# A change to a kernel

A Trainium2 kernel in raw Bass. Each change is traced through the code before it is run; then its result is given, and at the end why.

## The inputs

From the reference program:

~~~python
D_MODEL = 1024
BATCH = 1
SEQ = 2048
DEPTH = 1
D_G = D_MODEL // 4
N_GROUPS = 5
D_MIX = N_GROUPS * D_G
N_SUB = 4
HEAD_DIM = D_G // N_SUB
CONV_A = 3
CONV_D = 31
CHUNK = 128
POOL_WINDOWS = (2, 4, 8, 16)
MEM_LEN = 256
LN_EPS = 1e-5
DEEPNORM_ALPHA = (2.0 * DEPTH) ** 0.25
DEEPNORM_BETA = (8.0 * DEPTH) ** -0.25
SPLIT_SIZES = (D_G, D_G, D_G, D_G, D_G, D_G, D_G, D_G, D_G, D_MIX)
D_IN = sum(SPLIT_SIZES)
SPLIT_OFFSETS = tuple(int(o) for o in np.cumsum(SPLIT_SIZES)[:-1])
N_META = 16
GRID_W = 64
Q_BLOCK = 128
ROPE_THETA = 10000.0
MLA_HEADS = 4
Q_LORA = 256
KV_LORA = 128
NOPE_DIM = 128
ROPE_DIM = 64
V_DIM = 128
QK_DIM = NOPE_DIM + ROPE_DIM
GQA_HEADS = 4
GQA_KV_HEADS = 2
GQA_DIM = 128
AXIAL_HALF = GQA_DIM // 2
MLA_WIDTH = MLA_HEADS * V_DIM
GQA_WIDTH = GQA_HEADS * GQA_DIM
MIX_WIDTH = MLA_WIDTH + GQA_WIDTH
IN_SPLITS = (Q_LORA, KV_LORA, ROPE_DIM, GQA_HEADS * GQA_DIM, GQA_KV_HEADS * GQA_DIM, GQA_KV_HEADS * GQA_DIM)
IN_COLS = sum(IN_SPLITS)
def setup_inputs(seed=0):
    out = dict(first_inputs(seed))
    for name, value in second_inputs(seed + 1).items():
        if name != "x":
            out[name + "_2"] = value
    return out
def setup_inputs(seed=0):
    import zlib
    import numpy as np
    out = dict(_drawn_inputs(seed))
    spreads = {}
    factors = {'sg_ln_g': 5.808,
     'sg_ln_b': 6.113,
     'sg_b': 3.312,
     'pool_scale': 2.736,
     'cc_dw_b': 3.941,
     'cc_ln_g': 3.944,
     'cc_ln_b': 3.445,
     'g_q_gqa_2': 3.469,
     'g_k_gqa_2': 3.15,
     'b_router_2': 3.089,
     'b_gate_up_2': 8.0,
     'b_down_2': 6.446,
     'ln2_b_2': 2.85}
    for name, (base, spread) in spreads.items():
        noise = np.random.default_rng([zlib.crc32(name.encode()), seed]).standard_normal(out[name].shape)
        drawn = base * np.exp(spread * noise) if base else spread * noise
        out[name] = __import__('jax').numpy.asarray(drawn.astype(out[name].dtype))
    for name, factor in factors.items():
        out[name] = (out[name] * factor).astype(out[name].dtype)
    return out
~~~

## The kernel

This version passes the check below. Parts that the changes do not touch are left out, as marked.

~~~python
import itertools
from contextlib import ExitStack, nullcontext
import numpy as np
import concourse.bass as bass
from concourse import mybir
ALU = mybir.AluOpType
ACT = mybir.ActivationFunctionType
AX = mybir.AxisListType.X
F32 = mybir.dt.float32
F32R = mybir.dt.float32r
I32 = mybir.dt.int32
U32 = mybir.dt.uint32
S = 2048
D = 1024
# ... lines 15 to 19 left out
GT = 52
# ... lines 21 to 25 left out
SQK_M = 192 ** -0.5
SQK_G = 128 ** -0.5
PC_CONVA, PC_DW, PC_DWB, PC_CLG, PC_CLB, PC_PS, PC_GQA, PC_GKV = 0, 6, 68, 70, 72, 74, 76, 78
# ... lines 29 to 37 left out
        at, held = {}, {}
# ... lines 39 to 44 left out
class Steps:
    def __init__(self, nc, name, names, since=None):
        self.sem = since.sem if since else nc.alloc_semaphore(name)
        self.n = since.last if since else 0
# ... lines 49 to 51 left out
    def step(self, *name):
        self.n += 1
        assert self.value[name] == self.n, (name, self.value[name], self.n)
        return self.sem, 1
    def at(self, *name):
        return self.sem, self.value[name]
class Loads:
    def __init__(self, nc, name, since=None):
        self.sem = since.sem if since else nc.alloc_semaphore(name)
        self.n = self.base = since.n if since else 0
# ... lines 62 to 64 left out
    def at(self, n):
        return self.sem, self.base + 16 * n
class Gate:
    def __init__(self, nc):
        self.over = {e: nc.alloc_semaphore(f"over_{e}") for e in ("pe", "dve", "act", "pool", "sp")}
        self.junk = nc.alloc_sbuf_tensor("junk", [128, 16], F32)
# ... lines 71 to 74 left out
def meet(nc, G):
# ... lines 76 to 79 left out
    nc.tensor.sem_inc(G.over["pe"], 1)
    nc.sync.sem_inc(G.over["sp"], 1)
# ... lines 82 to 89 left out
def mixer_stage(nc, A, banks, yTd, ident, eps_ln, ctx):
    M = Stage()
    M.A, M.yTd, M.ident, M.eps = A, yTd, ident, eps_ln
    def sb(name, shape, dt=F32):
        return ctx.enter_context(nc.sbuf_tensor("m_" + name, shape, dt))
# ... lines 95 to 136 left out
    M.ps, M.full = banks.ap, banks.full
# ... lines 138 to 177 left out
    M.bank = banks.turns(proj, (0, 1, 2)) | banks.turns(misc, (3, 4, 5, 6, 7))
    M.v, M.a, M.g = Steps(nc, "steps_vector", v), Steps(nc, "steps_scalar", a), Steps(nc, "steps_pool", g)
    M.const, M.kv = Loads(nc, "m_const"), Loads(nc, "m_kv")
# ... lines 181 to 187 left out
    at = M.place[M.groups[n]]
# ... lines 189 to 205 left out
    sp, A = nc.sync, M.A
# ... lines 207 to 239 left out
    pe, ps, full, bank, v, a, g = nc.tensor, M.ps, M.full, M.bank, M.v, M.a, M.g
    def opened(key):
        b, _, before = bank[key]
# ... lines 243 to 369 left out
def mixer_act(nc, M):
    act, ps, v, a, A = nc.scalar, M.ps, M.v, M.a, M.A
# ... lines 372 to 402 left out
    def weigh(c, m):
# ... lines 404 to 406 left out
        for h in range(4):
            p = ps[M.bank[("s", c, m, h % 2)][0]]
            t = act.activation(M.pe_[:, h, :], p[:, (h // 2) * 256:(h // 2 + 1) * 256], ACT.Exp,
                               bias=nb[:, h:h + 1], scale=0.125, accum_out=sm[:, h:h + 1])
# ... lines 411 to 435 left out
    for c in range(4):
# ... lines 437 to 488 left out
        act.activation(M.tmp[:, 0, :], p[:, :], ACT.Sqrt, bias=M.eps[:], scale=1.0).then_inc(*a.step("var", c))
        for j in range(2):
            p = product("pool", c, j)
            act.activation(M.yT[:, 4 + j, :], p[:, :], ACT.Copy, scale=M.pc[:, PC_PS + j:PC_PS + j + 1]).then_inc(*a.step("pool", c, j))
# ... lines 493 to 497 left out
        for j in range(2):
            act.activation(M.acc[:, j, :], M.acc[:, j, :], ACT.Silu, bias=M.pc[:, PC_CLB + j:PC_CLB + j + 1],
                           scale=M.pc[:, PC_CLG + j:PC_CLG + j + 1]).then_inc(*a.step("silu", c, j))
        split(c, 9)
        act.wait_ge(*v.at("gag", c, 3))
        act.activation(M.st[:, 48:52], M.st[:, 41:48:2], ACT.Sqrt, bias=M.eps[:], scale=1.0).then_inc(*a.step("gsd", c))
# ... lines 504 to 522 left out
    dve, ps, v, a, g = nc.vector, M.ps, M.v, M.a, M.g
# ... lines 524 to 707 left out
def join_stage(nc, A, banks, yTd, h0d, w2r, eps_ln, since, ctx):
    J = Stage()
    J.A, J.yTd, J.h0d, J.w2r, J.eps = A, yTd, h0d, w2r, eps_ln
    def sb(name, shape, dt=F32):
        return ctx.enter_context(nc.sbuf_tensor("j_" + name, shape, dt))
# ... lines 713 to 718 left out
    J.LN = sb("LN", [128, 4, 1024])
# ... lines 720 to 722 left out
    J.ps, J.full = banks.ap, banks.full
# ... lines 724 to 726 left out
    g = [("mul", -1, 1), ("add", -1, 1)]
    for i in range(17):
# ... lines 729 to 738 left out
        g += [("mul", i, 0)] if now else []
        g += [("mul", i - 1, 1), ("add", i - 1, 1)] if back else []
    J.bank = banks.turns([("out", i, n) for i in range(16) for n in range(2)], tuple(range(8)))
    J.v, J.a, J.g = Steps(nc, "", v, since.v), Steps(nc, "", a, since.a), Steps(nc, "", g, since.g)
# ... lines 743 to 750 left out
    sp, A = nc.sync, J.A
# ... lines 752 to 785 left out
    pe, ps, v = nc.tensor, J.ps, J.v
    def opened(i, n):
        b, _, before = J.bank[("out", i, n)]
# ... lines 789 to 815 left out
def join_act(nc, J):
    act, a, v = nc.scalar, J.a, J.v
    for i, n in enumerate(("ln_emb_g_2", "ln_emb_b_2", "ln_g", "ln_b")):
        act.dma_start(J.LN[:, (2, 3, 0, 1)[i], :], bcast(J.A[n], 1024)).then_inc(*J.lnld.more())
# ... lines 820 to 827 left out
    def deviation(i, q):
        z = J.st[0:NM if i < 0 else 128, i % 2, q]
        act.wait_ge(*v.at("ag", i, q))
        act.activation(z[:, 14:15], z[:, 13:14], ACT.Sqrt, bias=J.eps[0:NM if i < 0 else 128, :], scale=1.0).then_inc(*a.step("sd", i, q))
# ... lines 832 to 844 left out
def join_dve(nc, J):
# ... lines 846 to 875 left out
    for i in range(17):
# ... lines 877 to 885 left out
        if i >= 1:
            y = J.x[:, (i - 1) % 3]
            dve.wait_ge(*g.at("mul", i - 1, 0))
            dve.tensor_tensor(y, y, J.LN[:, 1, :], ALU.add).then_inc(*v.step("first", i - 1, 1))
# ... lines 890 to 897 left out
def join_pool(nc, J):
    pool, g, v = nc.gpsimd, J.g, J.v
    pool.wait_ge(J.lnld.sem, J.lnld.n)
    def scale(i, q, x):
        n = NM if i < 0 else 128
        pool.wait_ge(*v.at("ts", i, q))
        pool.tensor_tensor(x, x, J.LN[0:n, 2 * q, :], ALU.mult).then_inc(*g.step("mul", i, q))
        if q:
            pool.wait_ge(*g.at("mul", i, q))
            pool.tensor_tensor(x, x, J.LN[0:n, 3, :], ALU.add).then_inc(*g.step("add", i, q))
    scale(-1, 1, J.h0[0:NM, 1])
    for i in range(17):
        if i < 16:
            scale(i, 0, J.x[:, i % 3])
        if i >= 1:
            scale(i - 1, 1, J.h0[:, (i - 1) % 2])
# ... lines 914 to 917 left out
def project_stage(nc, A, banks, h0d, qTd, kTd, vd, w2r, early, ident, eps_rms, since, ctx):
    P = Stage()
    P.A, P.h0d, P.qTd, P.kTd, P.vd, P.ident, P.eps = A, h0d, qTd, kTd, vd, ident, eps_rms
    def sb(name, shape, dt=F32):
        return ctx.enter_context(nc.sbuf_tensor("p_" + name, shape, dt))
# ... lines 923 to 943 left out
    P.ps, P.full = banks.ap, banks.full
# ... lines 945 to 962 left out
    P.bank = banks.turns(z, (0, 1, 2, 3, 4)) | banks.turns(b, (5, 6, 7))
    P.a, P.v, P.g = Steps(nc, "", a, since.a), Steps(nc, "", v, since.v), Steps(nc, "", g, since.g)
    P.const = Loads(nc, "p_const")
# ... lines 966 to 974 left out
    sp, A = nc.sync, P.A
# ... lines 976 to 1015 left out
    pe, ps, v, a, g, ident = nc.tensor, P.ps, P.v, P.a, P.g, P.ident
    def opened(*key):
        b, _, before = P.bank[key]
# ... lines 1019 to 1110 left out
def project_act(nc, P):
    act, ps, a, v, st = nc.scalar, P.ps, P.a, P.v, P.st
# ... lines 1113 to 1129 left out
    for n, _, r, whole in P.tiles:
        before = None
# ... lines 1132 to 1147 left out
        if whole:
            act.activation(st[0:r, 8:9], st[0:r, 0:1], ACT.Sqrt, bias=P.eps[0:r, :], scale=1.0 / 256).then_inc(*a.step("sd1", n))
        act.activation(st[0:r, 9:16], st[0:r, 1:8], ACT.Sqrt, bias=P.eps[0:r, :], scale=1.0 / 128).then_inc(*a.step("sd", n))
# ... lines 1151 to 1154 left out
        if whole:
            act.activation(P.an[0:r, 0:256], p[0:r, 0:256], ACT.Copy, scale=st[0:r, 16:17]).then_inc(*a.step("aq", n))
        act.activation(P.an[0:r, 256:384], p[0:r, 256:384], ACT.Copy, scale=st[0:r, 17:18]).then_inc(*a.step("ak", n))
# ... lines 1158 to 1160 left out
        for k in range(0 if whole else 2, 3):
            t = act.activation(P.aT[:, k, 0:r], p[:, k * 128:k * 128 + r], ACT.Copy, scale=P.pc[:, k:k + 1])
# ... lines 1163 to 1185 left out
    dve, ps, a, v, g, st = nc.vector, P.ps, P.a, P.v, P.g, P.st
# ... lines 1187 to 1265 left out
    pool, g, v, A = nc.gpsimd, P.g, P.v, P.A
# ... lines 1267 to 1300 left out
class Early:
    def __init__(self, nc):
        with ExitStack() as life:
            def sb(name, shape, dt=F32):
                return life.enter_context(nc.sbuf_tensor("a_" + name, shape, dt))
# ... lines 1306 to 1313 left out
        with ExitStack() as life:
            raw = life.enter_context(nc.sbuf_tensor("r_raw", [128, 2, 8, 512], F32, side="right"))
            life.enter_context(nc.sbuf_tensor("a_front", [128, 26608 // 4], F32))
# ... lines 1317 to 1322 left out
    def rotated(self, nc, ctx):
        self.KR = ctx.enter_context(nc.sbuf_tensor("a_KR", [128, 2, L], F32R, side="right"))
# ... lines 1325 to 1329 left out
        for to, h in ((self.K0, 0), (self.KR, 4)):
            sp.dma_start(to[:, :, 15 * 128:S].bitcast(F32), kTd[:, h, :, 15 * 128:S].rearrange("z p n -> p z n")).then_inc(*on.more())
def attend_stage(nc, A, banks, qTd, kTd, vd, od, ident, early, ctx):
    P = Stage()
    P.A = A
    P.early = early
    P.qTd, P.kTd, P.vd, P.od, P.ident = qTd, kTd, vd, od, ident
    def sb(name, shape, dt=F32):
        return ctx.enter_context(nc.sbuf_tensor("a_" + name, shape, dt))
# ... lines 1339 to 1342 left out
    P.QR = ctx.enter_context(nc.sbuf_tensor("a_QR", [128, 2, S], F32R, side="right"))
# ... lines 1344 to 1346 left out
    P.ps, P.full = banks.ap, banks.full
# ... lines 1348 to 1372 left out
    P.bank = banks.turns(s, (0, 1, 2, 3, 4)) | banks.turns(t, (5, 6)) | banks.turns(o, (7,))
# ... lines 1374 to 1396 left out
    sp, qTd, kTd, vd = nc.sync, P.qTd, P.kTd, P.vd
# ... lines 1398 to 1455 left out
    pe, ps, v, a, ident = nc.tensor, P.ps, P.v, P.a, P.ident
    def opened(*key):
        b, _, before = P.bank[key]
# ... lines 1459 to 1523 left out
def attend_act(nc, P):
    act, ps, v, a = nc.scalar, P.ps, P.v, P.a
    for m in range(P.N + 6):
# ... lines 1527 to 1532 left out
        for what, n, c in by_turns(m):
# ... lines 1534 to 1542 left out
            if what == "s" and n < P.N:
# ... lines 1544 to 1550 left out
                act.activation(P.P[:, n % 2, lo:lo + w], p[:, 0:w], ACT.Exp, bias=P.sc[:, n % 2, 6:7],
                               scale=SQK_M if P.steps[n][0] < 4 else SQK_G,
                               accum_out=P.sc[:, n % 2, 8 + c:9 + c]).then_inc(*a.step("s", n, c))
def attend_dve(nc, P):
    dve, ps, v, a = nc.vector, P.ps, P.v, P.a
# ... lines 1556 to 1604 left out
def route_stage(nc, A, banks, h0d, od, h1d, sumd, tabd, R, W, ident, eps_ln, eps_rms, since, ctx):
    P = Stage()
    P.A, P.h0d, P.od, P.h1d, P.sumd, P.tabd, P.R, P.ident, P.eps_ln, P.eps_rms = A, h0d, od, h1d, sumd, tabd, R, ident, eps_ln, eps_rms
    def sb(name, shape, dt=F32):
        return ctx.enter_context(nc.sbuf_tensor("o_" + name, shape, dt))
# ... lines 1610 to 1616 left out
    P.LN = sb("LN", [128, 2, 1024])
    P.br = sb("br", [128, 32])
    P.erow = sb("erow", [128, 32])
    P.before = sb("before", [128, 128])
# ... lines 1621 to 1643 left out
    P.C = sb("C", [128, 32])
# ... lines 1645 to 1649 left out
    P.ps, P.full = banks.ap, banks.full
# ... lines 1651 to 1659 left out
    for i in range(18):
# ... lines 1661 to 1677 left out
        g += [("mul", i), ("add", i)] if now else []
    b += [("cnt",), ("tab",)]
    v += [("end", k) for k in range(34)]
    P.bank = banks.turns(b, tuple(range(8)))
    P.a, P.v, P.g = Steps(nc, "", a, since.a), Steps(nc, "", v, since.v), Steps(nc, "", g, since.g)
    P.const, P.tab0, P.scat = (Loads(nc, "o_" + n) for n in ("const", "zt", "scatter"))
# ... lines 1684 to 1687 left out
def route_sync(nc, P):
    sp, A, v = nc.sync, P.A, P.v
# ... lines 1690 to 1699 left out
    for d in (P.h1d, P.sumd):
        sp.dma_start(d[S:S + 128, :], P.zrow[:]).then_inc(*P.tab0.more())
    for i in range(16):
# ... lines 1703 to 1709 left out
        for d in (P.h1d, P.sumd):
# ... lines 1711 to 1714 left out
    pe, ps, v, a, g, ident = nc.tensor, P.ps, P.v, P.a, P.g, P.ident
    def opened(*key):
        b, _, before = P.bank[key]
# ... lines 1718 to 1776 left out
def route_act(nc, P):
    act, ps, v, a = nc.scalar, P.ps, P.v, P.a
# ... lines 1779 to 1781 left out
    def norms(i):
# ... lines 1783 to 1791 left out
        act.activation(z[:, 2:4], z[:, 0:2], ACT.Sqrt, bias=P.eps_rms[:], scale=1.0 / 512).then_inc(*a.step("sd", i))
# ... lines 1793 to 1805 left out
    for i in range(18):
# ... lines 1807 to 1814 left out
        if i < 16:
            act.wait_ge(*v.at("ag", i))
            act.activation(P.sl_[:, 14:15], P.sl_[:, 13:14], ACT.Sqrt, bias=P.eps_ln[:], scale=1.0).then_inc(*a.step("lsd", i))
        if i + 2 < 16:
            norms(i + 2)
        if 1 <= i < 17:
            ex = P.ex[:, (i - 1) % 2]
            act.wait_ge(*v.at("neg", i - 1))
            act.activation(ex[:, 0:4], ex[:, 0:4], ACT.Exp, bias=ex[:, 4:5], scale=1.0, accum_out=ex[:, 5:6]).then_inc(*a.step("exp", i - 1))
def route_dve(nc, P):
    dve, ps, v, a, g, R = nc.vector, P.ps, P.v, P.a, P.g, P.R
# ... lines 1826 to 1843 left out
            dve.tensor_tensor(P.oTl[:, i % 2, ks, :].rearrange("p a b -> p (a b)"), ps[P.bank[("to", i, hf)][0]][:, :],
                              P.oTh[:, i % 2, ks, :].rearrange("p a b -> p (a b)").bitcast(F32), ALU.subtract).then_inc(*v.step("to", i, hf))
# ... lines 1846 to 1851 left out
    def norm(i):
# ... lines 1853 to 1865 left out
        link(dve.tensor_copy(P.C[:], p[:, 0:32]), "C", i)
# ... lines 1867 to 1907 left out
    for i in range(18):
# ... lines 1909 to 1912 left out
        if i < 16:
            residual(i, 1)
            norm(i)
# ... lines 1916 to 1959 left out
def route_pool(nc, P):
    pool, A, v, g, R = nc.gpsimd, P.A, P.v, P.g, P.R
    pool.dma_start(P.LN[:, 0, :], bcast(A["ln1_g_2"], 1024)).then_inc(*P.const.more())
    pool.dma_start(P.LN[:, 1, :], bcast(A["ln1_b_2"], 1024)).then_inc(*P.const.more())
# ... lines 1964 to 1971 left out
    for i in range(18):
        if i < 16:
            x = P.h1[:, i % 3]
            pool.wait_ge(*v.at("ts", i))
            pool.tensor_tensor(x, x, P.LN[:, 0, :], ALU.mult).then_inc(*g.step("mul", i))
            pool.wait_ge(*g.at("mul", i))
            pool.tensor_tensor(x, x, P.LN[:, 1, :], ALU.add).then_inc(*g.step("add", i))
# ... lines 1979 to 1993 left out
def experts_stage(nc, A, banks, h1d, sumd, tabd, R, ident, ctx):
    E = Stage()
    E.A, E.h1d, E.sumd, E.tabd, E.R, E.ident = A, h1d, sumd, tabd, R, ident
    def sb(name, shape, dt=F32):
        return ctx.enter_context(nc.sbuf_tensor("e_" + name, shape, dt))
# ... lines 1999 to 2002 left out
    E.G, E.T = banks.ap[0:5], banks.ap[5:8]
    E.raw = R.raw[:].rearrange("p c k n -> p c (k n)")
    E.wh = sb("wh", [128, 2, 2048], F32R)
    E.wl = sb("wl", [128, 2, 2048], F32R)
    E.bg = sb("bg", [16, 128])
    E.bgT = sb("bgT", [128, 16])
    E.one = sb("one", [128, 16])
    E.bd = sb("bd", [128, 1024])
    E.own = sb("own", [128, 4, 2], I32)
    sb("even", [128, 88])
    E.idx, E.hx = R.idx, R.hx
    E.hT = sb("hT", [128, 2, 8, 512], F32R)
    E.aTh = sb("aTh", [128, 8, 512], F32R)
    E.aTl = sb("aTl", [128, 8, 512], F32R)
    E.gate = sb("gate", [128, 512])
    E.up = sb("up", [128, 2, 512])
    E.Y = sb("Y", [128, 4, 1024])
    E.junk = sb("junk", [128, 8])
    E.raw_full, E.raw_in, E.raw_free = R.raw_full, sem("raw_in"), sem("raw_free")
    E.hi_full = sem("hi_full")
    E.w_full, E.w_free = sem("w_full"), sem("w_free")
    E.bg_full, E.bg_free = sem("bg_full"), sem("bg_free")
    E.bd_full, E.bd_free = sem("bd_full"), sem("bd_free")
    E.idx_full, E.rows_in = R.idx_full, R.rows_in
    E.hx_full, E.hx_free = sems("hx_full", 4), sems("hx_free", 4)
    E.t_full, E.t_hi, E.t_free = sems("t_full", 3), sems("t_hi", 3), sems("t_free", 3)
    E.hT_full = sems("hT_full", 4)
    E.aT_full, E.bias_full = sem("aT_full"), sem("bias_full")
    E.g_full, E.g_free = sems("g_full", 5), sems("g_free", 5)
    E.bias_in, E.l_in = sem("bias_in"), sem("l_in")
    E.glu, E.sig, E.a_full, E.a_hi = sem("glu"), sem("sig"), sem("a_full"), sem("a_hi")
    E.out_full, E.y_full, E.out_free = sems("out_full", 4), sems("y_full", 4), sems("out_free", 4)
    E.own_in, E.own_full, E.summed = sem("own_in"), sem("own_full"), sem("summed")
    E.dv, E.warmed = sem("dv"), sem("warmed")
    return E
def take(eng, s, n=1):
    eng.wait_ge(s, n)
    eng.sem_inc(s, -n)
def product_bank(c, b):
    return b if b or c % 2 == 0 else 4
def rows_bank(b, hf):
    return (2 * b + hf) % 3
WIDTHS = (192, 224, 256, 352, 432, 512)
TAKEN = (192, 256, 432, 512)
BOTH = 256
def by_width(eng, m, program, widths):
    if len(widths) == 1:
        program(widths[0])
        return
    n = len(widths) // 2
    with eng.If(m <= widths[n - 1]):
        by_width(eng, m, program, widths[:n])
    with eng.If(m > widths[n - 1]):
        by_width(eng, m, program, widths[n:])
def present(eng, r, b):
    return eng.If(r > b) if b else nullcontext()
SWIGLU_ALPHA = 1.702
def groups(E, eng):
    return eng.Fori(0, eng.value_load(E.R.ngr, min_val=1, max_val=GT - 1))
def entry(E, eng, row, q, lo, hi):
    return eng.value_load(E.R.tab[row:row + 1, bass.ds(q, 1)], min_val=lo, max_val=hi)
class Ahead:
    def __init__(self, E, eng, name):
        self.E, self.eng = E, eng
        self.now, self.next, self.last, self.rows = (eng.alloc_register(f"e_{name}_{n}") for n in ("now", "next", "last", "rows"))
        for reg, row, q in ((self.now, 1, 0), (self.next, 1, 1), (self.rows, 4, 0)):
            eng.reg_mov(reg, entry(E, eng, row, q, 0, 512 if row == 4 else 4))
    def group(self):
        snap = self.eng.snap
        return snap(self.now, min_val=1, max_val=4), snap(self.next, min_val=0, max_val=4), snap(self.rows, min_val=0, max_val=512)
    def look(self, q):
        self.eng.reg_mov(self.rows, entry(self.E, self.eng, 4, q + 1, 0, 512))
        self.eng.reg_mov(self.last, entry(self.E, self.eng, 1, q + 2, 0, 4))
    def move(self):
        self.eng.reg_mov(self.now, self.eng.snap(self.next, min_val=0, max_val=4))
        self.eng.reg_mov(self.next, self.eng.snap(self.last, min_val=0, max_val=4))
def experts_sync(nc, E):
    sp, A = nc.sync, E.A
    def landed(c):
        take(sp, E.raw_full[c % 2], 16)
        sp.sem_inc(E.raw_in, 1)
    def weights(c, src):
        take(sp, E.raw_free)
        sp.dma_start(E.raw[:, c % 2], src).then_inc(E.raw_full[c % 2], 16)
        landed(c)
    def bias(e):
        sp.dma_start(E.bg[:], A["bgu"][bass.ds(e, 1), :].rearrange("o (t p) -> (o t) p", p=128)).then_inc(E.bg_full, 16)
    bias(entry(E, sp, 0, 0, 0, NE - 1))
    landed(0)
    landed(1)
    with groups(E, sp) as q:
        e = entry(E, sp, 0, q, 0, NE - 1)
        en = entry(E, sp, 0, q + 1, 0, NE - 1)
        for c in range(6):
            if c == 0:
                take(sp, E.bg_free)
                bias(en)
            if c == 2:
                take(sp, E.bd_free)
                sp.dma_start(E.bd[:], A["bdn"][bass.ds(e, 1), :].broadcast_to([128, 1024])).then_inc(E.bd_full, 16)
            d = (c + 2) % 6
            src = A["wgu"][bass.ds(e if c < 2 else en, 1), d] if d < 4 else A["wdn"][bass.ds(e, 1), d - 4]
            weights(d, src.rearrange("o p n -> p (o n)"))
def experts_pool(nc, E):
    pool = nc.gpsimd
    def places(row):
        return E.tabd[bass.ds(row, 512), :].rearrange("(j p) o -> p j o", p=128)
    def gather(r, b):
        with pool.If(r > b):
            take(pool, E.hx_free[b])
            pool.indirect_dma_start(out=E.hx[:, b, :], out_offset=None, in_=E.h1d,
                                    in_offset=bass.IndirectOffsetOnAxis(ap=E.idx[:, b, 0:1], axis=0)).then_inc(E.rows_in[b], 16)
            pool.reg_mov(fetched[b], pool.snap(fetched[b], min_val=0, max_val=16 * GT) + 16)
    def gathered(r, b):
# ... lines 2117 to 2129 stand in the diff
    for x in (kept["r2"], kept["blk2"]):
        pool.reg_mov(x, 0)
    for x in fetched:
        pool.reg_mov(x, 16)
    for b in range(4):
        pool.wait_ge(E.rows_in[b], 16)
    first = entry(E, pool, 1, 0, 1, 4)
    for n, value in (("r1", first), ("row1", entry(E, pool, 2, 0, 0, NE * CAP - 512)), ("blk1", entry(E, pool, 3, 0, 0, 4 * GT))):
        pool.reg_mov(kept[n], value)
    for b in range(4):
        with present(pool, first, b):
            take(pool, E.hx_free[b])
            pool.sem_inc(E.hx_full[b], 1)
    with pool.Fori(0, pool.value_load(E.R.ngr, min_val=1, max_val=GT - 4) + 1) as q:
        r = entry(E, pool, 1, q + 1, 0, 4)
        row = entry(E, pool, 2, q + 1, 0, NE * CAP - 512)
        r1, row1, blk1, r2, blk2 = (pool.snap(kept[n], min_val=0, max_val=m)
                                    for n, m in zip(names, (4, NE * CAP - 512, 4 * GT, 4, 4 * GT)))
        pool.dma_start(E.idx[:], places(row), allow_slow_non_contiguous=True).then_inc(E.idx_full, 16)
        pool.wait_ge(E.idx_full, q * 16 + 32)
        blk = entry(E, pool, 3, q + 1, 0, 4 * GT)
        for b in range(4):
            gather(r, b)
# ... lines 2153 to 2159 stand in the diff
            pool.sem_inc(E.own_full, 1)
        for n, value in zip(names, (r, row, blk, r1, blk1)):
            pool.reg_mov(kept[n], value)
def experts_pe(nc, E):
    pe, ident = nc.tensor, E.ident
    for s in E.hx_free:
        pe.sem_inc(s, 1)
    pe.sem_inc(E.w_free, 1)
    def rows(b, hf):
        t = rows_bank(b, hf)
        if hf == 0:
            take(pe, E.hx_full[b])
        take(pe, E.t_free[t])
        for k in range(4):
            x = pe.transpose(E.T[t][:, k * 128:(k + 1) * 128], E.hx[:, b, (4 * hf + k) * 128:(4 * hf + k + 1) * 128], ident[:])
        x.then_inc(E.t_full[t], 1)
    def bias():
        take(pe, E.bg_full, 16)
        take(pe, E.t_free[2])
        pe.transpose(E.T[2][:, 0:16], E.bg[:, :], ident[0:16, 0:16]).then_inc(E.bias_full, 1)
    def gate_up(v, blocks):
        narrower = max((w for w in WIDTHS if w < v), default=0)
        for b in range((v + 127) // 128):
            with present(pe, blocks, b) if 128 * b > narrower else nullcontext():
                take(pe, E.hT_full[b])
        with pe.Fori(0, 4):
            for j, z in itertools.product(range(2), range(2)):
                p = E.G[2 * j + z]
                take(pe, E.g_free[2 * j + z])
                both = p[:, :].rearrange("p (y n) -> p y n", y=2)[:, :, 0:min(v, 256)]
                for k in range(8):
                    if z == 0 and k % 4 == 0:
                        take(pe, E.w_full)
                    wh, wl = (w[:, j, (2 * k + z) * 128:(2 * k + z + 1) * 128] for w in (E.wh, E.wl))
                    if v <= BOTH:
                        t = pe.matmul(both, wh, E.hT[:, :, k, 0:v], start=(k == 0), stop=False)
                    else:
                        t = pe.matmul(p[:, 0:v], wh, E.hT[:, 0, k, 0:v], start=(k == 0), stop=False)
                    if z == 0 and k == 0:
                        t.then_inc(E.w_free, 1)
                    if v > BOTH:
                        pe.matmul(p[:, 0:v], wh, E.hT[:, 1, k, 0:v], start=False, stop=False)
                    t = pe.matmul(p[:, 0:v], wl, E.hT[:, 0, k, 0:v], start=False, stop=(k == 7))
                t.then_inc(E.g_full[2 * j + z], 1)
    def down(c, h, b, rn):
        g = product_bank(c, b)
        if h == 0:
            take(pe, E.g_free[g])
        n = 2 * (c - 4) + h
        for k in range(4):
            if b == 0 and k % 2 == 0:
                take(pe, E.w_full)
            if b == 0 and k == 0 and c == 4:
                take(pe, E.aT_full, 2 if h else 4)
            if b == 0 and k >= 2 and n == 1:
                take(pe, E.aT_full)
            if b == 0 and k == 0 and n == 0:
                bias()
            if b == 0 and k % 2 == 1:
                with pe.If(rn > n):
                    rows(n, k // 2)
            for m, (x, y) in enumerate(((E.aTh, E.wh), (E.aTh, E.wl), (E.aTl, E.wh))):
                t = pe.matmul(E.G[g][:, :], x[:, 4 * h + k, b * 128:(b + 1) * 128], y[:, h, k * 512:(k + 1) * 512],
                              start=(h == k == m == 0), stop=(h == 1 and k == 3 and m == 2))
                if b == k == m == 0:
                    t.then_inc(E.w_free, 1)
        if h:
            t.then_inc(E.g_full[g], 1)
    ahead = Ahead(E, pe, "pe")
    first, _, _ = ahead.group()
    for b in range(4):
        with present(pe, first, b):
            rows(b, 0)
            rows(b, 1)
    bias()
    with groups(E, pe) as q:
        r, rn, m = ahead.group()
        by_width(pe, m, lambda v: gate_up(v, r), WIDTHS)
        for c, h in itertools.product((4, 5), range(2)):
            for b in range(4):
# ... lines 2240 to 2244 left out
def experts_act(nc, E):
# ... lines 2246 to 2248 left out
    def rows(b, rn):
        with act.If(rn > b):
            for hf in range(2):
                t = rows_bank(b, hf)
                take(act, E.t_full[t])
                act.copy(E.hT[:, 0, 4 * hf:4 * hf + 4, b * 128:(b + 1) * 128],
                         E.T[t][:, :].rearrange("p (k n) -> p k n", k=4)).then_inc(E.t_hi[t], 1)
# ... lines 2256 to 2262 left out
    def gate_up(v):
        act.reg_mov(slot, 1)
        with act.Fori(0, 4) as c:
            now = act.snap(slot, min_val=0, max_val=1)
            raw = E.raw[:, bass.ds(now, 1), :].rearrange("p o n -> p (o n)")
            for j in range(2):
                y = E.up[:, j, 0:v]
                if v <= BOTH:
                    for z, to in ((0, E.gate[:, 0:v]), (1, y)):
                        take(act, E.g_full[2 * j + z])
                        act.activation(to, E.G[2 * j + z][:, 256:256 + v], ACT.Identity,
                                       bias=E.bgT[:, bass.ds(c * 4 + (2 * z + j), 1)], scale=1.0).then_inc(E.l_in, 1)
                high(j, 0, raw)
                take(act, E.glu)
                act.activation(E.gate[:, 0:v], E.gate[:, 0:v], ACT.Silu, scale=SWIGLU_ALPHA).then_inc(E.sig, 1)
# ... lines 2278 to 2281 left out
    def scale(c, b):
        take(act, E.out_full[b])
        y = E.Y[:, b, (c - 4) * 512:(c - 3) * 512]
        t = act.activation(y, y, ACT.Copy, scale=E.own[:, b, 1:2].bitcast(F32))
# ... lines 2286 to 2293 left out
    with groups(E, act) as q:
# ... lines 2295 to 2308 left out
        for b in range(4):
            with present(act, r, b):
                scale(4, b)
# ... lines 2312 to 2315 left out
        for b in range(4):
            with present(act, r, b):
                scale(5, b)
        ahead.move()
def experts_dve(nc, E):
    dve, junk = nc.vector, E.junk
    for s in E.g_free + E.t_free + E.out_free:
        dve.sem_inc(s, 1)
# ... lines 2324 to 2334 left out
    def rows(b, rn):
        with dve.If(rn > b):
            for hf in range(2):
# ... lines 2338 to 2340 left out
                low(E.hT[:, 1, ks, qs], E.T[t][:, :].rearrange("p (k n) -> p k n", k=4), E.hT[:, 0, ks, qs]).then_inc(E.t_free[t], 1)
            over(E.hT_full[b])
            over(E.hx_free[b])
    def bias():
        take(dve, E.bias_full)
        link(dve.tensor_tensor(E.bgT[:], E.T[2][:, 0:16], E.one[:], ALU.add))
        dve.sem_inc(E.t_free[2], 1)
        dve.sem_inc(E.bg_free, 1)
        dve.sem_inc(E.bias_in, 1)
# ... lines 2350 to 2355 left out
    def gate_up(v):
        dve.reg_mov(slot, 1)
        with dve.Fori(0, 4) as c:
            now = dve.snap(slot, min_val=0, max_val=1)
            raw = E.raw[:, bass.ds(now, 1), :].rearrange("p o n -> p (o n)")
            for j in range(2):
                p, q = E.G[2 * j], E.G[2 * j + 1]
                x, y = E.gate[:, 0:v], E.up[:, j, 0:v]
                if v <= BOTH:
                    for part, b in ((x, p), (y, q)):
                        take(dve, E.l_in)
                        dve.tensor_tensor(part, part, b[:, 0:v], ALU.add).then_inc(E.dv, 1)
                    take(dve, E.dv, 2)
                    dve.tensor_scalar(x, x, 7.0, None, ALU.min).then_inc(E.glu, 1)
                    link(dve.tensor_scalar(y, y, 8.0, None, ALU.min))
                else:
                    take(dve, E.g_full[2 * j])
                    dve.tensor_scalar(x, p[:, 0:v], E.bgT[:, bass.ds(c * 4 + j, 1)], 7.0, ALU.add, ALU.min).then_inc(E.glu, 1)
                    take(dve, E.g_full[2 * j + 1])
                    link(dve.tensor_scalar(y, q[:, 0:v], E.bgT[:, bass.ds(c * 4 + (2 + j), 1)], 8.0, ALU.add, ALU.min))
                dve.sem_inc(E.g_free[2 * j], 1)
                dve.sem_inc(E.g_free[2 * j + 1], 1)
                lows(j, 0, raw)
                take(dve, E.sig)
                dve.scalar_tensor_tensor(out=y, in0=y, scalar=-6.0, in1=x, op0=ALU.max, op1=ALU.mult).then_inc(E.a_full, 1)
                lows(j, 1, raw)
                take(dve, E.a_hi)
                ah, al = (a[:, bass.ds(c * 2 + j, 1), 0:v].rearrange("p o n -> p (o n)") for a in (E.aTh, E.aTl))
                low(al, y, ah).then_inc(E.aT_full, 1)
            dve.reg_mov(slot, now * -1 + 1)
    def outcome(c, b):
        g = product_bank(c, b)
        take(dve, E.g_full[g])
        if c == 4:
            take(dve, E.out_free[b])
        dve.scalar_tensor_tensor(out=E.Y[:, b, (c - 4) * 512:(c - 3) * 512], in0=E.G[g][:, :], scalar=1.0 / SWIGLU_ALPHA, in1=E.bd[:, (c - 4) * 512:(c - 3) * 512],
                                 op0=ALU.mult, op1=ALU.add).then_inc(E.out_full[b], 1)
        over(E.g_free[g])
    was = dve.alloc_register("e_was")
    dve.reg_mov(was, 0)
    ahead = Ahead(E, dve, "dve")
    first, _, _ = ahead.group()
    dve.memset(E.one[:], 0.0).then_inc(E.dv, 1)
    take(dve, E.dv)
    for c in range(4):
        dve.memset(E.one[:, 4 * c + 2:4 * c + 4], 1.0).then_inc(E.dv, 1)
    take(dve, E.dv, 4)
    for i in range(2):
        lows(0, i, E.raw[:, 0])
    for b in range(4):
        rows(b, first)
    bias()
    link(dve.memset(E.gate[:], 0.0))
    for x in (E.aTh, E.aTl):
        link(dve.tensor_copy(x[:], E.gate[:].unsqueeze(1).to_broadcast([128, 8, 512])))
    with groups(E, dve) as q:
        left = dve.snap(was, min_val=0, max_val=4)
        r, rn, m = ahead.group()
        for b in range(4):
            with dve.If(left > b):
                outcome(5, b)
        over(E.bd_free)
        for i in range(2):
            lows(1, i, E.raw[:, 0])
        by_width(dve, m, gate_up, TAKEN)
        bias()
        rows(0, rn)
        for i in range(2):
            lows(0, i, E.raw[:, 1])
        rows(1, rn)
        take(dve, E.bd_full, 16)
        for b in range(4):
            with present(dve, r, b):
                outcome(4, b)
        for i in range(2):
            lows(1, i, E.raw[:, 1])
        ahead.look(q)
        rows(2, rn)
        for i in range(2):
            lows(0, i, E.raw[:, 0])
        rows(3, rn)
        dve.reg_mov(was, r)
        ahead.move()
    left = dve.snap(was, min_val=0, max_val=4)
# ... lines 2440 to 2447 stand in the diff
    C.LN = sb("LN", [128, 2, 1024])
    C.y = sb("y", [128, 6, 1024])
    C.o = sb("o", [128, 4, 1024])
    C.st = sb("st", [128, 3, 32])
    a, v, g = [], [], []
    for i in range(18):
        if i < 16:
            v += [("st0", i), ("st1", i), ("ag", i)]
# ... lines 2456 to 2465 stand in the diff
    C.outst = [Loads(nc, "", s) for s in since.h1st + [since.tab0]]
    return C
def norm_sync(nc, C):
# ... lines 2469 to 2482 stand in the diff
def norm_act(nc, C):
    act, v, a = nc.scalar, C.v, C.a
    act.dma_start(C.LN[:, 0, :], bcast(C.A["ln2_g_2"], 1024)).then_inc(*C.const.more())
    act.dma_start(C.LN[:, 1, :], bcast(C.A["ln2_b_2"], 1024)).then_inc(*C.const.more())
    for i in range(17):
        if i < 16:
            z = C.st[:, i % 3, :]
            act.wait_ge(*v.at("ag", i))
            act.activation(z[:, 14:15], z[:, 13:14], ACT.Sqrt, bias=C.eps[:], scale=1.0).then_inc(*a.step("sd", i))
# ... lines 2492 to 2500 stand in the diff
        ins.then_inc(*v.step(*name))
        dve.wait_ge(*v.at(*name))
    for i in range(18):
        if i < 16:
# ... lines 2505 to 2511 stand in the diff
        if 1 <= i < 17:
# ... lines 2513 to 2531 stand in the diff
    G = Gate(nc)
    eps_ln, eps_rms, eps_sum = (G.junk[:, j:j + 1] for j in (5, 6, 7))
    h0d = nc.dram_tensor("h0d", (L, D), F32).ap()
    yTd = nc.dram_tensor("yTd", (8, 128, 10, 256), F32).ap()
    qTd = nc.dram_tensor("qTd", (2, 10, 128, S), F32).ap()
    kTd = nc.dram_tensor("kTd", (2, 7, 128, L), F32).ap()
    vd = nc.dram_tensor("vd", (6, 128, NT, 2, 128), F32).ap()
    od = nc.dram_tensor("od", (S, D), F32).ap()
    h1d = nc.dram_tensor("h1d", (S + 128, D), F32).ap()
    sumd = nc.dram_tensor("sumd", (S + 128, D), F32).ap()
    tabd = nc.dram_tensor("tabd", (NE * CAP, 2), I32).ap()
    ready = nc.alloc_semaphore("ready")
    nc.sync.dma_start(ident[:], A["ident"]).then_inc(ready, 16)
    nc.vector.memset(eps_ln, LN_EPS).then_inc(ready, 1)
    nc.vector.memset(eps_rms, RMS_EPS).then_inc(ready, 1)
    nc.vector.memset(eps_sum, LN_EPS / ALPHA ** 2).then_inc(ready, 1)
    nc.vector.memset(G.junk[:, 0:5], 0.0).then_inc(ready, 1)
    for eng in (nc.tensor, nc.vector, nc.scalar, nc.gpsimd):
        eng.wait_ge(ready, 20)
    with ExitStack() as ctx:
        M = mixer_stage(nc, A, banks, yTd, ident, eps_ln, ctx)
        mixer_sync(nc, M)
        mixer_act(nc, M)
        mixer_pool(nc, M)
        mixer_pe(nc, M)
        mixer_dve(nc, M)
        meet(nc, G)
    keys = ExitStack()
    early = Early(nc)
    with nc.sbuf_tensor("w2r", [128, 8, 1472], F32) as w2r:
        with ExitStack() as ctx:
            J = join_stage(nc, A, banks, yTd, h0d, w2r, eps_ln, M, ctx)
            join_sync(nc, J)
            join_act(nc, J)
            join_pool(nc, J)
            join_pe(nc, J)
            join_dve(nc, J)
            meet(nc, G)
        early.rotated(nc, keys)
        with ExitStack() as ctx:
            P = project_stage(nc, A, banks, h0d, qTd, kTd, vd, w2r, early, ident, eps_rms, J, ctx)
            project_sync(nc, P)
            project_pool(nc, P)
            project_pe(nc, P)
            project_act(nc, P)
            project_dve(nc, P)
            meet(nc, G)
    with ExitStack() as ctx:
        F = attend_stage(nc, A, banks, qTd, kTd, vd, od, ident, early, ctx)
        attend_sync(nc, F)
        attend_pe(nc, F)
        attend_act(nc, F)
        attend_dve(nc, F)
        meet(nc, G)
    keys.close()
    R = Route(nc, early.raw)
    with ExitStack() as ctx:
        T = route_stage(nc, A, banks, h0d, od, h1d, sumd, tabd, R, early, ident, eps_ln, eps_rms, P, ctx)
        route_sync(nc, T)
        route_pool(nc, T)
        route_pe(nc, T)
        route_act(nc, T)
        route_dve(nc, T)
        meet(nc, G)
    with ExitStack() as ctx:
        E = experts_stage(nc, A, banks, h1d, sumd, tabd, R, ident, ctx)
        experts_sync(nc, E)
        experts_pool(nc, E)
        experts_pe(nc, E)
        experts_act(nc, E)
# ... lines 2602 to 2608 stand in the diff
        norm_dve(nc, C)
def host_arrays(x, mem, w_in, conv_a_w, sg_ln_g, sg_ln_b, sg_w, sg_b, pool_w, pool_scale, cc_dw_w, cc_dw_b,
                cc_ln_g, cc_ln_b, cc_pw_w, w_kv, w_out, ln_g, ln_b, meta_tokens_2, ln_emb_g_2, ln_emb_b_2,
                w_in_2, g_q_a_2, w_q_b_2, g_kv_a_2, w_kv_b_2, g_q_gqa_2, g_k_gqa_2, g_o_mla_2, g_o_gqa_2,
                w_o_2, ln1_g_2, ln1_b_2, w_router_2, b_router_2, w_gate_up_2, b_gate_up_2, w_down_2,
                b_down_2, ln2_g_2, ln2_b_2):
    def kp(w):
        k = w.shape[0] // 128
        return np.ascontiguousarray(w.reshape(k, 128, -1).transpose(1, 0, 2))
    def cols(v):
        return v.reshape(-1, 128).T
    A = {}
    A["x"] = x[0]
    A["xT"] = kp(x[0].T)
    A["memT"] = kp(mem[0].T)
    A["w1"] = np.ascontiguousarray(w_in[0].reshape(8, 128, 14, 256).transpose(2, 1, 0, 3))
    A["wkv"] = kp(w_kv[0])
    A["wout"] = kp(w_out[0])
    A["sgw"] = np.ascontiguousarray(sg_w[0].transpose(2, 0, 1))
    A["sgb"] = np.ascontiguousarray(np.repeat(sg_b[0], 64, axis=0).reshape(2, 128, 128).transpose(1, 0, 2))
    bd = np.zeros((128, 2, 128), pool_w.dtype)
    for g in range(4):
        lo = 64 * (g % 2)
        bd[lo:lo + 64, g // 2, lo:lo + 64] = pool_w[0, g]
    A["poolw"] = bd
    A["pw"] = kp(cc_pw_w[0])
    A["pc"] = np.ascontiguousarray(np.concatenate(
        [cols(conv_a_w[0]), cols(cc_dw_w[0]), cols(cc_dw_b[0]), cols(cc_ln_g[0]), cols(cc_ln_b[0]),
         cols(pool_scale[0]), cols(g_q_a_2[0]), cols(g_kv_a_2[0])], axis=1))
    for n, v in (("sg_ln_g", sg_ln_g), ("sg_ln_b", sg_ln_b), ("ln_g", ln_g), ("ln_b", ln_b),
                 ("g_q_gqa_2", g_q_gqa_2), ("g_k_gqa_2", g_k_gqa_2), ("ln1_g_2", ln1_g_2), ("ln1_b_2", ln1_b_2),
                 ("ln2_g_2", ln2_g_2), ("ln2_b_2", ln2_b_2), ("b_router_2", b_router_2)):
        A[n] = v[0]
    A["g_o"] = np.concatenate([g_o_mla_2[0], g_o_gqa_2[0]])
    A["ln_emb_g_2"], A["ln_emb_b_2"] = ln_emb_g_2, ln_emb_b_2
    A["meta"] = meta_tokens_2
    A["w2"] = kp(w_in_2[0])
    A["wqb"] = kp(w_q_b_2[0])
    A["wkvb"] = w_kv_b_2[0]
    A["wo2"] = kp(w_o_2[0])
    A["wr"] = kp(w_router_2[0])
    gu = w_gate_up_2[0].reshape(32, 8, 128, 4, 2, 128, 2)
    A["wgu"] = np.ascontiguousarray(gu.transpose(0, 3, 2, 4, 1, 6, 5)).reshape(32, 4, 128, 4096)
    A["bgu"] = np.ascontiguousarray(b_gate_up_2[0].reshape(32, 4, 256, 2).transpose(0, 1, 3, 2)).reshape(32, 2048)
    A["wdn"] = np.ascontiguousarray(w_down_2[0].reshape(32, 8, 128, 2, 512).transpose(0, 3, 2, 1, 4)).reshape(32, 2, 128, 4096)
    A["bdn"] = b_down_2[0]
    return A
def shape_constants():
    C = {}
    f = np.float32
    C["onm"] = np.full((128, 128), 1.0 / 256, f)
    i = np.arange(128)
    C["tri"] = (i[:, None] <= i[None, :]).astype(f)
    C["ident"] = np.eye(128, dtype=f)
    C["before"] = (i[:, None] < i[None, :]).astype(f)
    prc = np.zeros((128, 2, 17), f)
    for g, w in enumerate((2, 4, 8, 16)):
        lo = 64 * (g % 2)
        prc[lo:lo + 64, g // 2, 0:16] = f(1) / np.minimum(np.arange(16) + 1, w).astype(f)
        prc[lo:lo + 64, g // 2, 16] = 1.0 / w
    C["prc"] = prc
    t = np.arange(S)
    pos = np.concatenate([t + NM, np.arange(NM)])
    row = np.concatenate([t // 64, np.full(NM, -1)])
    col = np.concatenate([t % 64, np.arange(NM)])
    def rope(p_, dim):
        inv = f(10000.0) ** (-np.arange(0, dim, 2, dtype=f) / f(dim))
        ang = p_.astype(f)[:, None] * inv[None, :].astype(f)
        return np.cos(ang).astype(f), np.sin(ang).astype(f)
    c1, s1 = rope(pos, 64)
    cr, sr = rope(row, 64)
    cc, sc = rope(col, 64)
    R = np.concatenate([c1, c1, -s1, s1, cr, cr, cc, cc, -sr, sr, -sc, sc], axis=1)
    pad = np.zeros((17 * 128 - L, R.shape[1]), f)
    C["rope"] = np.ascontiguousarray(np.concatenate([R, pad]).reshape(17, 128, 384))
    C["qcol"] = np.arange(128, dtype=f).reshape(128, 1)
    C["erow"] = np.broadcast_to(np.arange(32, dtype=f), (128, 32)).copy()
    C["thr"] = np.broadcast_to(np.arange(1, 16, dtype=f) * 128, (128, 15)).copy()
    C["tokid"] = np.ascontiguousarray(np.arange(S, dtype=np.int32).reshape(16, 128).T)
    return C
# ... lines 2689 to 2697 left out
    A = {k[3:]: nc.dram_tensor(k, v.shape, _mybir.dt.from_np(v.dtype), kind="ExternalInput").ap()
         for k, v in arrays.items()}
# ... lines 2700 to 2703 left out
~~~

## The check

Each version is built for the chip and then run in the instruction-level simulator with its race detector on. The run must end, and the outputs must be finite and agree with the reference within bounds. A version can fail by a data race, a semaphore race, a deadlock, NaN or inf, wrong values, a read of memory that it has not written, or a refusal by the build. The simulator fills memory that was never written with NaN and refuses most reads of bytes that still belong to an earlier tile.

## Change 1, to the kernel above

~~~diff
--- before.py
+++ after.py
@@ -2117,13 +2117,17 @@
         with pool.If(r > b):
             pool.wait_ge(E.rows_in[b], pool.snap(fetched[b], min_val=16, max_val=16 * GT))
             pool.sem_inc(E.hx_full[b], 1)
-    def add(r, blk, b):
+    def add(r, b):
         with pool.If(r > b):
             take(pool, E.y_full[b])
             pool.indirect_dma_start(out=E.sumd, out_offset=bass.IndirectOffsetOnAxis(ap=E.own[:, b, 0:1], axis=0),
                                     in_=E.Y[:, b, :], in_offset=None, compute_op=ALU.add).then_inc(E.summed, 16)
-            pool.wait_ge(E.summed, blk * 16 + (16 * b + 16))
-            pool.sem_inc(E.out_free[b], 1)
+    def added(r, blk):
+        with pool.If(r > 0):
+            pool.wait_ge(E.summed, blk * 16 + pool.snap(kept["r2"], min_val=1, max_val=4) * 16)
+        for b in range(4):
+            with pool.If(r > b):
+                pool.sem_inc(E.out_free[b], 1)
     names = ("r1", "row1", "blk1", "r2", "blk2")
     kept = {n: pool.alloc_register("e_" + n) for n in names}
     fetched = [pool.alloc_register(f"e_fetched{b}") for b in range(4)]
@@ -2153,7 +2157,8 @@
         for b in range(4):
             gathered(r, b)
         for b in range(4):
-            add(r2, blk2, b)
+            add(r2, b)
+        added(r2, blk2)
         with pool.If(r1 > 0):
             pool.dma_start(E.own[:], places(row1), allow_slow_non_contiguous=True).then_inc(E.own_in, 16)
             pool.wait_ge(E.own_in, q * 16 + 16)
@@ -2440,8 +2445,9 @@
     for b in range(4):
         with dve.If(left > b):
             outcome(5, b)
-def norm_stage(nc, A, sumd, out, eps, since, ctx):
+def norm_stage(nc, A, banks, sumd, out, eps, since, ctx):
     C = Stage()
+    C.ps = banks.ap
     C.A, C.sumd, C.out, C.eps = A, sumd, out, eps
     def sb(name, shape, dt=F32):
         return ctx.enter_context(nc.sbuf_tensor("c_" + name, shape, dt))
@@ -2456,10 +2462,10 @@
             a += [("sd", i)]
         if 1 <= i < 17:
             v += [("rs", i - 1), ("mr", i - 1)]
-            a += [("norm", i - 1)]
-            g += [("mul", i - 1)]
+            a += [("norm", i - 1, 0), ("norm", i - 1, 1)]
+            g += [("add", i - 1, 0), ("add", i - 1, 1)]
         if i >= 2:
-            v += [("add", i - 2)]
+            v += [("mul", i - 2, 0), ("mul", i - 2, 1)]
     C.a, C.v, C.g = Steps(nc, "", a, since.a), Steps(nc, "", v, since.v), Steps(nc, "", g, since.g)
     C.const = Loads(nc, "c_const")
     C.yld = [Loads(nc, "", s) for s in since.obld + since.hbld]
@@ -2469,14 +2475,14 @@
     sp = nc.sync
     def load(i):
         if i >= 6:
-            sp.wait_ge(*C.a.at("norm", i - 6))
+            sp.wait_ge(*C.a.at("norm", i - 6, 1))
         sp.dma_start(C.y[:, i % 6], C.sumd[i * 128:(i + 1) * 128, :]).then_inc(*C.yld[i % 6].more())
     for i in range(5):
         load(i)
     for i in range(16):
         if i + 5 < 16:
             load(i + 5)
-        sp.wait_ge(*C.v.at("add", i))
+        sp.wait_ge(*C.g.at("add", i, 1))
         sp.dma_start(C.out[i * 128:(i + 1) * 128, :], C.o[:, i % 4]).then_inc(*C.outst[i % 4].more())
     for s in C.outst:
         sp.wait_ge(s.sem, s.n)
@@ -2492,9 +2498,11 @@
         if i >= 1:
             z = C.st[:, (i - 1) % 3, :]
             act.wait_ge(*v.at("mr", i - 1))
-            if i >= 5:
-                act.wait_ge(*C.outst[(i - 1) % 4].at((i - 1) // 4))
-            act.activation(C.o[:, (i - 1) % 4], C.y[:, (i - 1) % 6], ACT.Identity, bias=z[:, 16:17], scale=z[:, 15:16]).then_inc(*a.step("norm", i - 1))
+            for n in range(2):
+                if i >= 5:
+                    act.wait_ge(*v.at("mul", i - 5, n))
+                act.activation(C.ps[2 * ((i - 1) % 4) + n][:, :], C.y[:, (i - 1) % 6, 512 * n:512 * n + 512], ACT.Identity,
+                               bias=z[:, 16:17], scale=z[:, 15:16]).then_inc(*a.step("norm", i - 1, n))
 def norm_dve(nc, C):
     dve, v, a = nc.vector, C.v, C.a
     def link(ins, *name):
@@ -2505,7 +2513,7 @@
             y, z = C.y[:, i % 6], C.st[:, i % 3, :]
             dve.wait_ge(*C.yld[i % 6].at(i // 6 + 1))
             if i >= 3:
-                dve.wait_ge(*a.at("norm", i - 3))
+                dve.wait_ge(*a.at("norm", i - 3, 1))
             dve.bn_stats(z[:, 0:6], y[:, 0:512]).then_inc(*v.step("st0", i))
             link(dve.bn_stats(z[:, 6:12], y[:, 512:1024]), "st1", i)
             dve.bn_aggr(z[:, 12:14], z[:, 0:12]).then_inc(*v.step("ag", i))
@@ -2513,19 +2521,24 @@
             z = C.st[:, (i - 1) % 3, :]
             dve.wait_ge(*a.at("sd", i - 1))
             link(dve.reciprocal(z[:, 15:16], z[:, 14:15]), "rs", i - 1)
-            dve.scalar_tensor_tensor(out=z[:, 16:17], in0=z[:, 12:13], scalar=-1.0, in1=z[:, 15:16],
-                                     op0=ALU.mult, op1=ALU.mult).then_inc(*v.step("mr", i - 1))
+            dve.tensor_scalar(z[:, 16:17], z[:, 12:13], -1.0, z[:, 15:16], ALU.mult, ALU.mult).then_inc(*v.step("mr", i - 1))
         if i >= 2:
-            o = C.o[:, (i - 2) % 4]
-            dve.wait_ge(*C.g.at("mul", i - 2))
-            dve.tensor_tensor(o, o, C.LN[:, 1, :], ALU.add).then_inc(*v.step("add", i - 2))
+            if i == 2:
+                dve.wait_ge(C.const.sem, C.const.n)
+            for n in range(2):
+                dve.wait_ge(*a.at("norm", i - 2, n))
+                if i >= 6 and n == 0:
+                    dve.wait_ge(*C.outst[(i - 2) % 4].at((i - 2) // 4))
+                dve.tensor_tensor(C.o[:, (i - 2) % 4, 512 * n:512 * n + 512], C.ps[2 * ((i - 2) % 4) + n][:, :], C.LN[:, 0, 512 * n:512 * n + 512],
+                                  ALU.mult).then_inc(*v.step("mul", i - 2, n))
 def norm_pool(nc, C):
     pool, g = nc.gpsimd, C.g
     pool.wait_ge(C.const.sem, C.const.n)
     for i in range(16):
-        o = C.o[:, i % 4]
-        pool.wait_ge(*C.a.at("norm", i))
-        pool.tensor_tensor(o, o, C.LN[:, 0, :], ALU.mult).then_inc(*g.step("mul", i))
+        for n in range(2):
+            o = C.o[:, i % 4, 512 * n:512 * n + 512]
+            pool.wait_ge(*C.v.at("mul", i, n))
+            pool.tensor_tensor(o, o, C.LN[:, 1, 512 * n:512 * n + 512], ALU.add).then_inc(*g.step("add", i, n))
 def build(nc, A, out):
     ident = nc.alloc_sbuf_tensor("ident", [128, 128], F32)
     banks = Banks(nc)
@@ -2602,7 +2615,7 @@
         experts_dve(nc, E)
         meet(nc, G)
     with ExitStack() as ctx:
-        C = norm_stage(nc, A, sumd, out, eps_sum, T, ctx)
+        C = norm_stage(nc, A, banks, sumd, out, eps_sum, T, ctx)
         norm_sync(nc, C)
         norm_act(nc, C)
         norm_pool(nc, C)
~~~

### Trace

1. The diff, in order.
 - `add(r, b)`: drops the wait on `E.summed` and the increment of `out_free[b]` after each scatter-add to `sumd`.
 - `added(r, blk)`: one wait on `E.summed`, then up to four `out_free` increments.
 - Main pool loop: four `add` calls, then `added(r2, blk2)`.
 - `norm_stage`: takes `banks`, and adds `C.ps`. Step lists: `norm` and `add` on two halves for ACT and Pool, `mul` on two halves for DVE.
 - `norm_sync`: waits on `norm(i-6, 1)` and `g.add(i, 1)`.
 - `norm_act`: writes PSUM banks `2*((i-1)%4)+n` and waits `v.mul(i-5, n)`.
 - `norm_dve`: `mr` becomes `tensor_scalar`. It multiplies PSUM by `LN[0]` into `C.o`, taking over the `outst` wait.
 - `norm_pool`: adds `LN[1]` in place.
 - `build`: passes `banks`.

2. Value of the new wait. The old last wait for a group of r blocks was `blk*16 + 16*(r-1) + 16` = 16(blk+r). The new one is `blk * 16 + pool.snap(kept["r2"]...) * 16`, the same number. With blk=0, r=4 it waits for 64, and four DMAs add 16 each, so 64 needs all of them. With blk=4, r=2 it waits for 96. An early completion of one DMA cannot meet the wait, because the value is the complete sum. `kept["r2"]` is rewritten only at the end of the loop body, after `added`, so it still equals `r2`. While it is 0, in trips q=0 and q=1, `If(r > 0)` skips the snap with `min_val=1`.

3. Does the later release of `out_free` close a cycle? `add(r2, 3)` takes `y_full[3]`, which follows ACT `scale(5, 3)` and thus DVE `outcome(5, 3)`. `outcome` takes `out_free` only when `c == 4`. DVE runs every `outcome(5, b)` of a group before the next group's first `outcome(4, 0)`. All `y_full` therefore arrive without any new `out_free`. No cycle.

4. Operands of the in-flight DMAs. `E.Y[:, b, :]` is read until `summed` completes, and DVE rewrites it only after `out_free[b]`, now issued after the full wait. `E.own` is reloaded by `pool.dma_start(E.own[:], ...)` after `added`, so its indices are stable. Both closed by the total wait.

5. Can two of the four accumulating DMAs touch the same bytes of `sumd`? The Trainium skill's DMA page warns that an accumulate beside another access of the same bytes loses data, with no order from a shared queue. A group is a stretch of one expert's places: `row` indexes `tabd` in `NE*CAP`, blocks are 128 places each. A token holds at most one place per expert, so real rows differ between blocks. Padding rows are the extra 128 at S; with r counting only occupied blocks, padding falls in the last block alone. The lines that fill `tabd` and compute r are left out, so this rests on the layout printed. Different groups remain separated, since `added` for one precedes `add` for the next. Overlap would be reported only if the detector widened an indirect destination to the whole tensor, which no printed line shows.

6. Step order in the norm stage. Trip i=2 of the v list: st0, st1, ag of 2; rs, mr of 1; mul(0,0), mul(0,1). `norm_dve` issues exactly that. The a list at i=2: sd 2, norm(1,0), norm(1,1); `norm_act` matches. The g list gives add(0,0), add(0,1), ..., add(15,1), as Pool issues. Last trips: i=16 gives norm(15,·), i=17 gives mul(15,·). The assertion in `step` holds.

7. PSUM banks. Tile 0 uses banks 0 and 1, tile 3 banks 6 and 7, tile 4 banks 0 and 1 again. At i=5 (tile 4), ACT waits `mul(0, n)`, the DVE read of the same bank. DVE waits `norm(t, n)` before reading. At i=16 (tile 15, banks 6, 7) the wait is `mul(11, n)`. Each bank alternates between engines, which meets the bank-collision rule in the skill's PSUM page. Each half is 512 fp32 = 2 KiB, one bank. ACT writes 4-byte elements; DVE has one PSUM tensor input, the other from SBUF; Pool sees only SBUF. All legal.

8. Do the experts leave a bank in use? The last products are taken by DVE `outcome(5, b)` through `g_full`, and the last `bias()` transpose is taken through `bias_full`. `meet` stands between the stages; its middle is left out, but it has a semaphore per engine, and the stage-to-stage SBUF reuse needs it too.

9. `C.o` slots. Tile 4 is written at DVE trip 6 after `outst[0].at(1)`, the finished store of tile 0. The n=1 half follows the same wait in order. The store waits `g.add(0, 1)`, whose count includes `add(0, 0)`; Pool's second half cannot stand in for the first because both increments are needed. ACT no longer touches `C.o`, so its lost `outst` wait leaves nothing open.

10. `C.y` and `C.st`. The load of tile 6 waits `norm(0, 1)`, a count that includes `norm(0, 0)`. The DVE statistics reads precede it through ag, sd, mr. `bn_stats(3)` overwrites st slot 0 after `norm(0, 1)`, the last reader of `z[:, 15:17]`.

11. `mr`: `tensor_scalar(z16, z12, -1.0, z15, mult, mult)` gives mean × -1 × rstd, the former value. `z15` is covered by `link(..., "rs")`, and `z12` by sd, which followed ag. An immediate beside a [P,1] scalar is a mix the experts also use, in the other order. `LN[0]` is covered by the DVE wait on `C.const` at i=2: `norm_act` is emitted earlier, so n=32. Pool keeps its own wait.

12. Cycle check in the norm stage: DVE trip i waits `norm(i-2)`, which needs `mr(i-2)` from trip i-1 and `mul(i-6)`. DVE trip 6 needs store 0, hence `add(0,1)`, hence `mul(0,1)` from trip 2. Everything points backwards.

13. Weighing. Values, counts, banks and order agree. The riskiest access is the group of unordered scatter-adds into `sumd`; it is closed by distinct rows within an expert and the total wait in `added`. The remaining doubt is how the detector treats indirect accumulates. The forecast is a pass.

Verdict before the run: it passes the check (chance of passing: 73 in 100).

### Result

The version passed the check. It also gave the right result on a Trainium2 chip.

## Why change 1 passed

A near version failed with a semaphore race:

~~~text
SemaphoreRace: Pool (I-32866) waits for semaphore $245 e_summed >= 16, which can be met by Pool (I-32829) (incremented it to 16) and also by Pool (I-32856) (incremented it to 64): on hardware the wait may pass after either.
~~~

From that version to this one:

~~~diff
--- before.py
+++ after.py
@@ -2123,8 +2123,10 @@
             pool.indirect_dma_start(out=E.sumd, out_offset=bass.IndirectOffsetOnAxis(ap=E.own[:, b, 0:1], axis=0),
                                     in_=E.Y[:, b, :], in_offset=None, compute_op=ALU.add).then_inc(E.summed, 16)
-    def added(r, blk, b):
-        with pool.If(r > b):
-            pool.wait_ge(E.summed, blk * 16 + (16 * b + 16))
-            pool.sem_inc(E.out_free[b], 1)
+    def added(r, blk):
+        with pool.If(r > 0):
+            pool.wait_ge(E.summed, blk * 16 + pool.snap(kept["r2"], min_val=1, max_val=4) * 16)
+        for b in range(4):
+            with pool.If(r > b):
+                pool.sem_inc(E.out_free[b], 1)
     names = ("r1", "row1", "blk1", "r2", "blk2")
     kept = {n: pool.alloc_register("e_" + n) for n in names}
@@ -2157,6 +2159,5 @@
         for b in range(4):
             add(r2, b)
-        for b in range(4):
-            added(r2, blk2, b)
+        added(r2, blk2)
         with pool.If(r1 > 0):
             pool.dma_start(E.own[:], places(row1), allow_slow_non_contiguous=True).then_inc(E.own_in, 16)
~~~

The easiest place to break was the batching of scatter-adds: up to four `indirect_dma_start` calls now go out before any wait on `E.summed`, and all increment it by 16.

The near version still waited per block, `blk * 16 + (16 * b + 16)`. The message shows its wait for 16 met by one increment that made the count 16 or by another that made it 64. These values fit a first group of four blocks with blk = 0; naming the two instructions as that group's first and last scatter-adds is likely, not printed. Passing the wait did not identify block 0, yet `pool.sem_inc(E.out_free[b], 1)` would have released its part of `E.Y`.

The passing version waits once for `blk * 16 + pool.snap(kept["r2"], min_val=1, max_val=4) * 16`. For blk = 0 and four blocks that is 64, reachable only when every addition has completed. All `out_free` increments come after it, and so does the reload of `E.own`.

The rule comes from the message, and the Trainium skill's DMA page agrees: engine completions of DMAs sharing a semaphore can fill one another's count. The kernel before the change used per-block waits too, but each stood before the next block's DMA was issued.

The trace in hindsight. The forecast was right, and step 2 decided it: the sum 16(blk+r) needs every scatter-add, which is what the near version's wait lacked. Step 2 is false in one detail: "While it is 0, in trips q=0 and q=1". At the end of trip 0, `r2` receives `r1`, which was set from `first`, at least 1. So `r2` is 0 in trip 0 only, and trip 1 already waits. The wait value stands.

Steps 5 and 8 rested on left-out lines: the filling of `tabd`, and the middle of `meet`. The result settles step 13's doubt about the detector: it accepted the unordered accumulates into `sumd`. The right chip result agrees with distinct rows but does not prove that for other routings.

To carry over. When several DMAs that increment one semaphore are issued before the first wait, check that each wait asks for the total of all issued so far, or that every increment it leaves out is ordered after the wait or after the increments it counts, and that every buffer release or index reload depending on them comes after it.
